# A change to a kernel

A Trainium2 kernel in raw Bass. Each change is traced through the code before it is run; then its result is given, and at the end why.

## The inputs

From the reference program:

~~~python
D_MODEL = 1024
BATCH = 1
SEQ = 1024
DEPTH = 1
DEC_BATCH = 1
DEC_SEQ = 64
PAST_LEN = 256
CHUNK = 64
MIX_WIDTH = D_MODEL
RWKV_WIDTH = MIX_WIDTH // 2
RWKV_HEAD = 64
RWKV_HEADS = RWKV_WIDTH // RWKV_HEAD
DECAY_LORA = 32
AAA_LORA = 32
GATE_LORA = 64
GLA_WIDTH = MIX_WIDTH - RWKV_WIDTH
GLA_HEADS = 4
GLA_DV = GLA_WIDTH // GLA_HEADS
GLA_DK = GLA_DV // 2
GLA_KEY_WIDTH = GLA_HEADS * GLA_DK
GLA_GATE_RANK = 16
GLA_TAU = 16.0
RWKV_PROJ = 3 * RWKV_WIDTH + DECAY_LORA + AAA_LORA + GATE_LORA
GLA_PROJ = 2 * GLA_KEY_WIDTH + GLA_WIDTH + GLA_GATE_RANK + GLA_WIDTH
IN_PROJ = RWKV_PROJ + GLA_PROJ
N_GROUPS = 4
EXPERTS_PER_GROUP = 4
N_EXPERTS = N_GROUPS * EXPERTS_PER_GROUP
TOP_K = 2
D_EXPERT = 512
RMS_EPS = 1e-6
LNX_EPS = 64e-5
kernel_name = "rwkv7_gla_hier_moe_streaming_step"
~~~

The reference program's inputs, by name, type and shape:

~~~text
x_prompt: float32 [1, 1024, 1024]
x_sample: float32 [1, 64, 1024]
c_prompt: float32 [1, 1024]
c_sample: float32 [1, 1024]
state_rwkv_shift: float32 [1, 1, 1664]
state_rwkv_wkv: float32 [1, 1, 8, 64, 64]
state_gla_kv: float32 [1, 1, 4, 64, 128]
w_ada: float32 [1, 1024, 6144]
b_ada: float32 [1, 6144]
norm1_g: float32 [1, 1024]
norm2_g: float32 [1, 1024]
w_in: float32 [1, 1024, 3216]
mu_shift: float32 [1, 1664]
w0: float32 [1, 512]
w_decay_up: float32 [1, 32, 512]
a0: float32 [1, 512]
w_a_up: float32 [1, 32, 512]
w_g_up: float32 [1, 64, 512]
k_k: float32 [1, 512]
k_a: float32 [1, 512]
r_k: float32 [1, 8, 64]
lnx_w: float32 [1, 512]
lnx_b: float32 [1, 512]
w_gla_gate_up: float32 [1, 16, 256]
b_gla_gate: float32 [1, 256]
gla_norm_g: float32 [1, 512]
w_out: float32 [1, 1024, 1024]
w_router_group: float32 [1, 1024, 4]
b_router_group: float32 [1, 4]
w_router_expert: float32 [1, 1024, 16]
b_router_expert: float32 [1, 16]
w_expert_gate: float32 [1, 16, 1024, 512]
w_expert_up: float32 [1, 16, 1024, 512]
w_expert_down: float32 [1, 16, 512, 1024]
w_ada_final: float32 [1024, 2048]
b_ada_final: float32 [2048]
normf_g: float32 [1024]
~~~

## The kernel

This version passes the check below. Parts that the changes do not touch are left out, as marked.

~~~python
from contextlib import ExitStack
import concourse.bass as bass
from concourse import mybir
F32 = mybir.dt.float32
I32 = mybir.dt.int32
U32 = mybir.dt.uint32
ALU = mybir.AluOpType
ACT = mybir.ActivationFunctionType
AX_X = mybir.AxisListType.X
P = 128
D = 1024
KT = D // P
SEQ = 1024
DEC = 64
# ... lines 15 to 18 left out
NJ = RW // P
# ... lines 20 to 24 left out
NB = (2 * T + NE * (P - 1)) // P
RMS_EPS, LNX_EPS = 1e-6, 64e-5
DECAY_SCALE = -0.6065306597126334
F_A, F_B, F_K, F_R, F_V, F_WG, F_BG = [NJ * i for i in range(7)]
# ... lines 29 to 42 left out
        def sb(name, shape, dt=F32):
            return ctx.enter_context(nc.sbuf_tensor(name, shape, dt))
# ... lines 45 to 55 left out
        psum = [banks[:, 512 * i:512 * i + 512] for i in range(8)]
        c = {
            "ident": sb("ident", [P, P]), "ones": sb("ones", [P, P]), "headones": sb("headones", [P, P]),
            "after": sb("after", [P, P]),
            "upto": sb("upto", [P, P]),
            "below": sb("below", [P, P]),
            "level": sb("level", [P, 7, P]),
# ... lines 63 to 87 left out
def need(eng, sem, value):
    if not isinstance(value, int) or value > 0:
        eng.wait_ge(sem, value)
def reg(eng, value):
    return value if isinstance(value, int) else eng.to_reg(value)
def modulation_block(nc, a, d, c, psum):
    with nc.cleanup_on_exit(), ExitStack() as ctx:
        def sem(name):
            return nc.alloc_semaphore(name=name)
        def sb(name, shape, dt=F32):
            return ctx.enter_context(nc.sbuf_tensor(name, shape, dt))
# ... lines 99 to 160 left out
        def _(sp):
            sp.dma_start(cs[0:1, :], a["c_prompt"]).then_inc(c_loaded, 16)
            sp.dma_start(cs[1:2, :], a["c_sample"]).then_inc(c_loaded, 16)
            def columns(u, src, bias, at):
                sp.dma_start(W[:, u], src[:, :, bass.ds(at, 1024)]).then_inc(w_loaded[u], 16)
                for q in range(4):
                    sp.dma_start(brow[32 * q:32 * q + 32, u, :], bias[:, bass.ds(at + 256 * q, 256)].to_broadcast([32, 256])).then_inc(w_loaded[u], 16)
# ... lines 168 to 195 left out
        def _(pool):
# ... lines 197 to 206 left out
            nc.gpsimd.affine_select(out=c["ident"][:, :], in_=c["ones"][:, :], pattern=[[1, P]], compare_op=ALU.is_equal,
                                    fill=0.0, base=0, channel_multiplier=-1).then_inc(ident_made, 1)
            nc.gpsimd.affine_select(out=c["after"][:, :], in_=c["ones"][:, :], pattern=[[1, P]], compare_op=ALU.is_gt,
                                    fill=0.0, base=0, channel_multiplier=-1).then_inc(ident_made, 1)
            nc.gpsimd.affine_select(out=c["upto"][:, :], in_=c["ones"][:, :], pattern=[[1, P]], compare_op=ALU.is_ge,
                                    fill=0.0, base=0, channel_multiplier=-1).then_inc(ident_made, 1)
            nc.gpsimd.affine_select(out=c["below"][:, :], in_=c["ones"][:, :], pattern=[[1, P]], compare_op=ALU.is_equal,
                                    fill=0.0, base=1, channel_multiplier=-1).then_inc(ident_made, 1)
# ... lines 215 to 224 left out
        def _(pe):
# ... lines 226 to 231 left out
            pe.transpose(psum[7][:, 0:NPAR], prow[0:NPAR, :], c["ident"][0:NPAR, 0:NPAR]).then_inc(p_turned, 1)
# ... lines 233 to 249 left out
            def step(g, u):
                before = reg(pe, g - 1)
                pe.wait_ge(ident_made, 1)
                pe.wait_ge(w_loaded[u], reg(pe, 40 * (g - u) + 80))
# ... lines 254 to 264 left out
        def _(act):
# ... lines 266 to 273 left out
            nc.scalar.copy(c["par"][:, :], psum[7][:, 0:NPAR]).then_inc(p_read, 1)
# ... lines 275 to 279 left out
            def evacuate(n, m):
                need(act, x_turned[0], n + 1)
                nc.scalar.copy(xT[:, 0:4, bass.ds(n * P, m)], bank4(x_b[0])[:, :, 0:m]).then_inc(x_read[0], 1)
# ... lines 283 to 300 left out
        def _(dve):
# ... lines 302 to 317 left out
            for k in range(7):
                nc.vector.tensor_tensor(c["level"][:, k, :], ge[:, k, :], ge[:, k + 1, :], ALU.subtract).then_inc(mask_step, 1)
            nc.vector.tensor_tensor(c["below"][:, :], c["below"][:, :], odd[:, :], ALU.mult).then_inc(mask_step, 1)
# ... lines 321 to 342 left out
def projection_block(nc, a, d, c, banks):
    with nc.cleanup_on_exit(), ExitStack() as ctx:
        sems = {}
        def sg(name):
            if name not in sems:
                sems[name] = nc.alloc_semaphore(name=name)
            return sems[name]
        def sb(name, shape, dt=F32):
            return ctx.enter_context(nc.sbuf_tensor(name, shape, dt))
# ... lines 352 to 364 left out
        out = {n: sb("out_" + n, [P, T]) for n in "ABKRWG"}
# ... lines 366 to 465 left out
        def _(pe):
# ... lines 467 to 503 left out
            def pair_of_heads(p):
# ... lines 505 to 512 left out
                for dst, slot, count, read, reads in (
# ... lines 514 to 518 left out
                    project(pe, dst, W[slot]).then_inc(sg(slot + "_done"), 1)
# ... lines 520 to 522 left out
        def _(act):
# ... lines 524 to 528 left out
            def take(n, src, done, index):
                need(act, sg(n + "_mixed"), done * 2)
                nc.scalar.copy(raw[n][:, 1:SEQ + 1], src[:, X1]).then_inc(sg(n + "_read"), 1)
                nc.scalar.copy(raw[n][:, SEQ + 2:], src[:, X2]).then_inc(sg(n + "_read"), 1)
                nc.scalar.copy(raw[n][:, SEQ + 1:SEQ + 2], sh[:, index]).then_inc(sg(n + "_before"), 1)
            act.wait_ge(sg("v_done"), 1)
            nc.scalar.copy(raw["v"][:, 1:SEQ + 1], B[:, X1]).then_inc(sg("lora_read"), 1)
            nc.scalar.copy(raw["v"][:, SEQ + 2:], B[:, X2]).then_inc(sg("lora_read"), 1)
            nc.scalar.copy(raw["v"][:, SEQ + 1:SEQ + 2], sh[:, 12:13]).then_inc(sg("lora_read"), 1)
            act.wait_ge(sg("lora_mixed"), 2)
            nc.scalar.activation(lora[0:32, :], kk[0:32, :], ACT.Tanh).then_inc(sg("lora_made"), 1)
            nc.scalar.copy(lora[32:64, :], kk[32:64, :]).then_inc(sg("lora_made"), 1)
            nc.scalar.activation(lora[64:128, :], kk[64:128, :], ACT.Sigmoid).then_inc(sg("lora_made"), 1)
            def features(j):
# ... lines 543 to 551 left out
                nc.scalar.copy(gate[:, :], A).then_inc(sg("g_read"), 1)
# ... lines 553 to 580 left out
            nc.scalar.copy(dg[:, :], A[0:GR, :]).then_inc(sg("dg_made"), 1)
            def pair_of_heads(p):
# ... lines 583 to 600 left out
                nc.scalar.copy(out["A"][:, :], A).then_inc(sg("made_A"), 1)
                need(act, sg("k_done"), NJ + 2 + 2 * p)
                need(act, sg("stored_B"), 16 * (NJ + p))
                nc.scalar.copy(out["B"][:, :], B).then_inc(sg("made_B"), 1)
                for i, (src, done, buf, name, before) in enumerate(((A, sg("r_done"), t1, "og0", "made_W"), (B, sg("v_done"), t2, "og1", "made_G"))):
# ... lines 606 to 608 left out
                    nc.scalar.activation(buf[:, :], src, ACT.Exp, scale=-1.0).then_inc(sg(name + "_exp"), 1)
                    need(act, sg(name + "_exp"), p + 1)
                    nc.scalar.activation(buf[:, :], buf[:, :], ACT.Ln, bias=1.0).then_inc(sg(name + "_log"), 1)
                    need(act, sg(name + "_log"), p + 1)
                    nc.scalar.activation(buf[:, :], buf[:, :], ACT.Exp, scale=-1.0).then_inc(sg(name + "_sig"), 1)
# ... lines 614 to 616 left out
        def _(dve):
# ... lines 618 to 624 left out
            def token_mix(n, dst, mu, done, index, step):
                r = raw[n]
                nc.vector.tensor_tensor(df[:, X1], r[:, 0:SEQ], r[:, 1:SEQ + 1], ALU.subtract).then_inc(sg("df_made"), 1)
                nc.vector.tensor_tensor(df[:, X2], r[:, SEQ + 1:T + 1], r[:, SEQ + 2:T + 2], ALU.subtract).then_inc(sg("df_made"), 1)
# ... lines 629 to 631 left out
                nc.vector.scalar_tensor_tensor(dst[:, X1], df[:, X1], mu, r[:, 1:SEQ + 1], ALU.mult, ALU.add).then_inc(sg(done), 1)
                nc.vector.scalar_tensor_tensor(dst[:, X2], df[:, X2], mu, r[:, SEQ + 2:], ALU.mult, ALU.add).then_inc(sg(done), 1)
            def centre(i):
# ... lines 635 to 639 left out
                nc.vector.tensor_tensor(tiles(b), tiles(b), mid[:, 0:NP].unsqueeze(2).to_broadcast([P, NP, P]), ALU.subtract).then_inc(sg("b_centred"), 1)
                nc.vector.tensor_scalar(b[:, X2], b[:, X2], mid[:, NP:NT], None, ALU.subtract).then_inc(sg("b_centred"), 1)
# ... lines 642 to 650 left out
            def features(j):
# ... lines 652 to 657 left out
                nc.vector.tensor_tensor(sig_w[:, :], b[:, :], sig_w[:, :], ALU.subtract).then_inc(sg("prev_made"), 1)
# ... lines 659 to 709 left out
            def pair_of_heads(p):
# ... lines 711 to 715 left out
                nc.vector.tensor_tensor(df[:, :], df[:, :], sig_a[:, :], ALU.subtract).then_inc(sg("la_made"), 1)
# ... lines 717 to 742 left out
def recurrence_block(nc, a, o, d, c, psum):
    with nc.cleanup_on_exit(), ExitStack() as ctx:
        sems = {}
        def sg(name):
            if name not in sems:
                sems[name] = nc.alloc_semaphore(name=name)
            return sems[name]
        def sb(name, shape, dt=F32):
# ... lines 751 to 758 stand in the diff
        G, Gs = sb("G", [P, 2, P]), sb("Gs", [P, 4, P])
        Ys, yrs, Os, ors = [sb(n, [P, NJ, P]) for n in ("Ys", "yrs", "Os", "ors")]
        yT = sb("yT", [P, KT, P])
        w_out = sb("w_out", [P, KT, D])
        wr = sb("wr", [P, KT, NG + NE])
# ... lines 764 to 770 left out
        st = sb("st", [P, 4])
        x_all = [a["x_prompt"].rearrange("a t d -> (a t) d"), a["x_sample"].rearrange("a t d -> (a t) d")]
        feat = d["feat"].rearrange("(f p) t -> p f t", p=P)
        GATE, SCALE, SHIFT = 0, 1, 2
        block = ctx.enter_context(nc.Block())
# ... lines 776 to 782 stand in the diff
            return sg(f"{kind}lv{g}_{event}")
        def wl(eng, what, k, g, n):
            per, off = COUNT[what]
# ... lines 786 to 791 stand in the diff
                eng.wait_ge(level_of(what, g), per * n)
        def four(buf, g, m):
            return buf[0:m, g, :].rearrange("p (a b) -> p a b", a=4)[:, :, 0:m]
        def four_b(bank, m):
# ... lines 796 to 803 stand in the diff
            return 6 if m == P else 5
        def steps(eng, front, back):
            front(0, 0, P, 0, 1)
            with eng.Fori(0, 3) as k:
                for u in (1, 0):
# ... lines 809 to 812 left out
        def _(sp):
            sp.dma_start(w_out[:, :, :], a["w_out"].rearrange("l (k p) n -> p (l k) n", p=P)).then_inc(sg("w_out_loaded"), 16)
            for r in range(2):
                for i, at in ((GATE, 2), (SCALE, 4), (SHIFT, 3)):
                    sp.dma_start(rows[:, r, i, :], d["mod"][r:r + 1, at * D:(at + 1) * D].to_broadcast([P, D])).then_inc(sg("rows_loaded"), 16)
            sp.dma_start(h2[:, :], a["norm2_g"].to_broadcast([P, D])).then_inc(sg("rows_loaded"), 16)
            sp.dma_start(wr[:, :, 0:NG], a["w_router_group"].rearrange("l (k p) n -> p (l k) n", p=P)).then_inc(sg("router_loaded"), 16)
            sp.dma_start(wr[:, :, NG:], a["w_router_expert"].rearrange("l (k p) n -> p (l k) n", p=P)).then_inc(sg("router_loaded"), 16)
            sp.dma_start(rbias[:, 0:NG], a["b_router_group"].to_broadcast([P, NG])).then_inc(sg("router_loaded"), 16)
            sp.dma_start(rbias[:, NG:], a["b_router_expert"].to_broadcast([P, NE])).then_inc(sg("router_loaded"), 16)
# ... lines 823 to 831 left out
            def front(n, u, m, n0, n1, x_src=x_all[0]):
# ... lines 833 to 835 left out
                cols = bass.ds(n * P, m)
                for lo, hi in ((0, 16), (16, 28), (28, 40)):
                    sp.dma_start(feats[u][:, lo:hi, 0:m], feat[:, lo:hi, cols]).then_inc(sg(f"feats{u}_loaded"), 16)
# ... lines 839 to 860 left out
        def _(pe):
            def turn(bank, src, m, n1, name):
                for j in range(src.shape[1]):
                    mm = pe.transpose(bank[0:m, j * P:(j + 1) * P], src[:, j, 0:m], ident[:, :])
                mm.then_inc(sg(name), 1)
            def scores(bank, lhs, rhs, g, m, name):
                for i in range(4):
# ... lines 868 to 877 stand in the diff
                    w(pe, "Y_read", n0)
                    pe.matmul(psum[7][:, :], headones[:, :], Ys[:, :, :].rearrange("p a b -> p (a b)"), start=True, stop=True).then_inc(sg("mu_done"), 1)
                def gvar():
                    w(pe, "O_squared", n0)
                    w(pe, "mu_read", n0)
                    pe.matmul(psum[7][:, :], ones[:, :], ors[:, :, :].rearrange("p a b -> p (a b)"), start=True, stop=True).then_inc(sg("gvar_done"), 1)
                def var():
# ... lines 885 to 887 left out
                def wo(half):
                    def run():
# ... lines 890 to 897 left out
                        mm.then_inc(sg(f"wo{half}_done"), 1)
                    return run
                def ht(half):
                    def run():
# ... lines 902 to 904 left out
                        for q in range(4):
                            mm = pe.transpose(b_[:, q * P:q * P + m], h2[0:m, (4 * half + q) * P:(4 * half + q + 1) * P], ident[0:m, 0:m])
                        mm.then_inc(sg(f"ht{half}_done"), 1)
# ... lines 908 to 914 left out
                    mm.then_inc(sg("rt_done"), 1)
                return {"mu": mu, "gvar": gvar, "var": var, "wo0": wo(0), "wo1": wo(1), "ht0": ht(0), "ht1": ht(1), "rt": rt}
            def front(n, u, m, n0, n1):
                F = feats[u]
                fA, fB, fK, fR, fV = [F[:, f:f + NJ, :] for f in (F_A, F_B, F_K, F_R, F_V)]
# ... lines 920 to 934 stand in the diff
                    elif name == "TB":
                        w(pe, "G_read", n0)
                        turn(psum[6], fB, m, n1, "TB_done")
                    elif name == "TV":
                        w(pe, "TB_read", n1)
                        turn(psum[6], fV, m, n1, "TV_done")
                    elif name == "TK":
                        w(pe, "TV_read", n1)
                        turn(psum[6], fK, m, n1, "TK_done")
                    elif name == "MT0":
                        w(pe, "TK_read", n1)
                        scores(psum[6], fK, fA, 0, m, "MT0_done")
# ... lines 947 to 957 stand in the diff
                        w(pe, "x1_made", 2 * n)
                        scores(psum[6], fK, fR, 0, m, "RKT0_done")
                    elif name == "RKT1":
                        w(pe, "RBT1_read", n1)
                        scores(psum[7], fK, fR, 1, m, "RKT1_done")
                    elif name == "ATT":
                        w(pe, "RKT0_read", n1)
                        for hh in (0, 2, 1, 3):
                            j, q = head(hh)
# ... lines 967 to 971 left out
                        mm.then_inc(sg("ATT_done"), 1)
                    elif name == "TGV":
                        w(pe, "RKT1_read", n1)
                        turn(psum[7], fGV, m, n1, "TGV_done")
# ... lines 976 to 982 stand in the diff
                        for names in fill[2 * k - 2:]:
                            for name in names:
# ... lines 985 to 1003 stand in the diff
                w(pe, "MT0_read", n1)
                w(pe, "MT1_read", n1)
                w(pe, "TV_read", n1)
                w(pe, "TKI_read", n1)
                w(pe, "ht1_read", n0)
                for h in range(8):
                    j, q = head(h)
                    g, i = h % 2, h // 2
                    if h % 2 == 0:
                        pe.matmul(psum[6][0:m, P * j:P * j + P], fA[:, j, 0:m], Ss[:, j, :], start=True, stop=False)
                    mm = pe.matmul(psum[6][0:m, 64 * h:64 * h + 64], MT[0:m, g, i * P:i * P + m], tV[0:m, 64 * h:64 * h + 64], start=False, stop=g == 1)
                mm.then_inc(sg("G_done"), 1)
                w(pe, "TGV_read", n1)
                wl(pe, "T_made", last(m) - 1, 0, n)
                for hh in range(4):
                    j, q = head(hh)
# ... lines 1020 to 1057 left out
                mm.then_inc(sg("Y_done"), 1)
            def turn_state(i):
                pe.wait_ge(sg("S_made"), 8 + i)
# ... lines 1061 to 1068 left out
            wl(pe, "TT_made", 6, 1, 7)
            for j in range(NJ):
                mm = pe.transpose(psum[5][:, j * 64:(j + 1) * 64], state_in[0:64, j * P:(j + 1) * P], ident[0:64, 0:64])
# ... lines 1072 to 1078 left out
            for name in ("mu", "gvar", "var", "wo0", "wo1", "ht0", "ht1", "rt"):
                bk[name]()
        @block.gpsimd
        def _(pool):
            nc.gpsimd.memset(eps[:, 0:1], LNX_EPS).then_inc(sg("eps_made"), 1)
            nc.gpsimd.memset(eps[:, 1:2], RMS_EPS).then_inc(sg("eps_made"), 1)
            nc.gpsimd.memset(S[:, :, :], 0.0).then_inc(sg("zero_states"), 1)
# ... lines 1086 to 1100 stand in the diff
        def _(act):
            nc.scalar.preload_act_table_set("natural_log_exp_and_others")
            act.wait_ge(sg("eps_made"), 2)
            def flat(t):
                return t[:, :, :].rearrange("p a b -> p (a b)")
            def rsqrt(out, src, scale, e, m, ready, name, count):
                nc.scalar.activation(out, src, ACT.Ln, scale=scale, bias=eps[0:m, e:e + 1]).then_inc(sg(ready), 1)
                w(act, ready, count)
                nc.scalar.activation(out, out, ACT.Exp, scale=-0.5).then_inc(sg(name), 1)
            def back(n0, m):
# ... lines 1111 to 1113 left out
                def gvar():
                    w(act, "gvar_done", n0)
                    rsqrt(flat(ors), psum[7][:, :], 1.0 / P, 1, P, "gvar_read", "gr_made", n0)
                def var():
# ... lines 1118 to 1124 left out
                def ht(half):
                    w(act, f"ht{half}_done", n0)
                    nc.scalar.copy(h2T[:, 4 * half:4 * half + 4, 0:m], psum[7 - half][:, :].rearrange("p (a b) -> p a b", a=4)[:, :, 0:m]).then_inc(sg(f"ht{half}_read"), 1)
                return yc, gvar, var, norm, ht
            def front(n, u, m, n0, n1):
                first = isinstance(n, int) and n == 0
                if not isinstance(n, int):
                    back.n2 = act.to_reg(2 * n)
                yc, gvar, var, norm, ht = back(n0, P)
                def take(bank, dst, name, free=None, scale=1.0):
                    if free:
                        w(act, free, n0)
                    w(act, name + "_done", n1)
                    nc.scalar.activation(dst, bank, ACT.Copy, scale=scale).then_inc(sg(name + "_read"), 1)
                def xk(k):
                    for g in range(2):
                        wl(act, "X_done", k, g, n)
                        if k > 1:
# ... lines 1143 to 1149 stand in the diff
                take(psum[6][0:m, :], tV[0:m, :], "TV", "Y_done")
                first or gvar()
# ... lines 1152 to 1157 stand in the diff
                first or norm()
                take(psum[7][0:m, :], tGV[0:m, :], "TGV", "O_done")
                take(psum[6][0:m, 0:256], tKI[0:m, :], "TKI", "U_done")
                first or ht(0)
                if m == P:
# ... lines 1163 to 1165 left out
                take(psum[6][0:m, :], Gn[0:m, :], "G", None, -1.0)
                w(act, "SU_done", n0)
                w(act, "yg_made", n0)
                take(psum[3][:, :].rearrange("p (a b) -> p a b", a=4)[:, :, 0:m], Os[:, :, 0:m], "O")
                w(act, "O_read", n1)
                nc.scalar.activation(ors[:, :, 0:m], Os[:, :, 0:m], ACT.Square).then_inc(sg("O_squared"), 1)
                take(psum[7][0:m, :], SA[0:m, :], "SA", "Y_done")
                w(act, "yr_made", n0)
                take(psum[1][:, :].rearrange("p (a b) -> p a b", a=4)[:, :, 0:m], Ys[:, :, 0:m], "Y")
            def turned(i):
                act.wait_ge(sg("S_turned"), i + 1)
                nc.scalar.copy(wkv[:, i, :], psum[4][0:64, :]).then_inc(sg("wkv_turned"), 1)
# ... lines 1178 to 1181 left out
            yc, gvar, var, norm, ht = back(9, DEC)
            for stage in (yc, gvar, var, norm):
# ... lines 1184 to 1186 left out
        @block.vector
        def _(dve):
            dve.sem_inc(sg("x1_stored"), 1)
            dve.sem_inc(sg("h2_stored"), 1)
            dve.wait_ge(sg("rows_loaded"), 112)
# ... lines 1192 to 1198 stand in the diff
                w(dve, free, n0) if isinstance(free, str) else wl_before(dve, "C_made", g, free[0])
                nc.vector.tensor_tensor(four(dst, g, m), four_b(bank, m), mask(mk, m), ALU.mult).then_inc(sg(name + "_read"), 1)
            def back(n, u, m, r, n0):
                F = feats[1 - u]
                def mu():
# ... lines 1204 to 1217 left out
                def add(half):
                    cols = slice(512 * half, 512 * half + 512)
                    w(dve, f"wo{half}_done", n0)
                    w(dve, "x1_stored", 16 * (n - 1) + 1)
                    nc.vector.tensor_tensor(x1[0:m, cols], psum[6 + half][0:m, :], rows[0:m, r, GATE, cols], ALU.mult).then_inc(sg(f"gated{half}"), 1)
                    w(dve, f"gated{half}", n0)
                    w(dve, "x_loaded", 16 * n)
                    nc.vector.tensor_tensor(x1[0:m, cols], x1[0:m, cols], x[0:m, cols], ALU.add).then_inc(sg("x1_made"), 1)
# ... lines 1226 to 1232 left out
                    w(dve, "rt_done", n0)
                    nc.vector.tensor_tensor(c["logits"][0:m, bass.ds(n - 1, 1), :].rearrange("p a b -> p (a b)"), psum[7][0:m, 0:NG + NE], rbias[0:m, :], ALU.add).then_inc(sg("rt_read"), 1)
                return mu, yg, yr, add, norm, rt
            def front(n, u, m, n0, n1):
                first = isinstance(n, int) and n == 0
# ... lines 1238 to 1255 stand in the diff
                    q = slice(64 * v, 64 * v + 64)
                    nc.vector.tensor_tensor(Ss[q, :, q], S[q, :, :], c["decay_mid"][q, :, at].to_broadcast([64, NJ, 64]), ALU.mult).then_inc(sg("Ss_made"), 1)
                w(dve, "O_done", n0)
                w(dve, "G_made", n0)
                for v in range(2):
                    q = slice(64 * v, 64 * v + 64)
                    nc.vector.tensor_tensor(Gs[q, v::2, :], G[q, :, :], c["gla_mid"][q, :, at].to_broadcast([64, 2, P]), ALU.mult).then_inc(sg("Gs_made"), 1)
# ... lines 1263 to 1275 stand in the diff
                masked("MT0", psum[6], MT, 0, "after", m, n0, n1, "G_done")
                masked("MT1", psum[7], MT, 1, "after", m, n0, n1, "G_done")
                first or yr()
                masked("RBT0", psum[6], RBT, 0, "upto", m, n0, n1, "Y_done")
                masked("RBT1", psum[7], RBT, 1, "upto", m, n0, n1, "Y_done")
# ... lines 1281 to 1284 left out
                masked("RKT0", psum[6], RKT, 0, "upto", m, n0, n1, "Y_done")
                masked("RKT1", psum[7], RKT, 1, "upto", m, n0, n1, "Y_done")
                w(dve, "ATT_done", n1)
                w(dve, "O_done", n0)
                nc.vector.tensor_tensor(ATT[0:m, :].rearrange("p (a b) -> p a b", a=4)[:, :, 0:m], four_b(psum[6], m), mask("upto", m), ALU.mult).then_inc(sg("ATT_read"), 1)
# ... lines 1290 to 1299 left out
                nc.vector.tensor_tensor(G[:, :, :], G[:, :, :], c["gla_end"][:, :, at].to_broadcast([P, 2, P]), ALU.mult).then_inc(sg("G_made"), 1)
# ... lines 1301 to 1305 left out
                nc.vector.tensor_tensor(S[:, :, :], S[:, :, :], c["decay_end"][:, :, at].to_broadcast([P, NJ, 64]), ALU.mult).then_inc(sg("S_made"), 1)
# ... lines 1307 to 1320 left out
            mu, yg, yr, add, norm, rt = back(9, 1, DEC, 1, 9)
# ... lines 1322 to 1329 left out
def experts_block(nc, a, d, c, psum):
    with nc.cleanup_on_exit(), ExitStack() as ctx:
        sems = {}
        def sg(name):
            if name not in sems:
                sems[name] = nc.alloc_semaphore(name="moe_" + name)
            return sems[name]
        def sb(name, shape, dt=F32):
            return ctx.enter_context(nc.sbuf_tensor("moe_" + name, shape, dt))
        ident, ones, after, logits = c["ident"], c["ones"], c["after"], c["logits"]
# ... lines 1340 to 1377 left out
        def w(eng, name, value):
            if not isinstance(value, int) or value > 0:
                eng.wait_ge(sg(name), value)
        def blocks(eng, step, passed=None):
            eng.wait_ge(sg("block_expert_made"), 2)
            last = eng.value_load(block_expert[0:1, NB:NB + 1], min_val=0, max_val=NB // 2 - 1)
# ... lines 1384 to 1394 left out
        def _(sp):
            sp.wait_ge(sg("zero_made"), 2)
            sp.dma_start(plan_rows, zero[:, :]).then_inc(sg("plan_zeroed"), 16)
            def step(b, u):
# ... lines 1399 to 1401 left out
                sp.dma_start(wg[:, u], gate[:, bass.ds(e, 1)].rearrange("p e k n -> p (e k) n")).then_inc(sg(f"gate{u}_loaded"), 16)
                w(sp, "up_done", before)
                sp.dma_start(wu[:, u], up[:, bass.ds(e, 1)].rearrange("p e k n -> p (e k) n")).then_inc(sg(f"up{u}_loaded"), 16)
                w(sp, "down1_done", before)
                sp.dma_start(wd[:, u], down[:, bass.ds(e, 1)].rearrange("p e k n -> p (e k) n")).then_inc(sg(f"down{u}_loaded"), 16)
# ... lines 1407 to 1414 left out
        def _(pool):
# ... lines 1416 to 1430 left out
            def step(b, u):
# ... lines 1432 to 1437 left out
                pool.indirect_dma_start(out=xg[:, u, :], out_offset=None, in_=d["h2"],
                                        in_offset=bass.IndirectOffsetOnAxis(ap=idx[:, u:u + 1], axis=0)).then_inc(sg(f"x{u}_loaded"), 16)
            blocks(pool, step)
        @block.tensor
        def _(pe):
            pe.wait_ge(sg("either_made"), 1)
            flat = either[:, :, :, :].rearrange("p n g e -> p (n g e)")
            pe.matmul(psum[0][:, 0:NT * NE], after[:, :], flat, start=True, stop=True).then_inc(sg("ranked"), 1)
            pe.matmul(psum[1][:, 0:NT * NE], ones[:, :], flat, start=True, stop=True).then_inc(sg("counted"), 1)
            def turn_x(b, u, h):
                pe.wait_ge(sg(f"x{u}_loaded"), 8 * (b + 2 - u))
# ... lines 1449 to 1451 left out
                mm.then_inc(sg(f"xT{h}_done"), 1)
            def gate_up(b, u, b1):
                pe.wait_ge(sg("xT0_read"), b1)
                pe.wait_ge(sg("xT1_read"), b1)
                for name, wt, bank, used in (("gate", wg, psum[0], "gate_read"), ("up", wu, psum[1], "hid_made")):
                    pe.wait_ge(sg(f"{name}{u}_loaded"), 8 * (b + 2 - u))
# ... lines 1458 to 1460 left out
                    mm.then_inc(sg(f"{name}_done"), 1)
# ... lines 1462 to 1467 left out
            def down_rows(b, u, b1):
                w(pe, "hT_read", b1)
                pe.wait_ge(sg(f"down{u}_loaded"), 8 * (b + 2 - u))
                for h in range(2):
# ... lines 1472 to 1474 left out
                    mm.then_inc(sg(f"down{h}_done"), 1)
# ... lines 1476 to 1484 left out
            last = blocks(pe, step)
# ... lines 1486 to 1489 left out
        def _(act):
# ... lines 1491 to 1495 left out
            def down_read(b, u, b1):
                w(act, f"y{u}_stored", 8 * (b - u))
                for h in range(2):
                    act.wait_ge(sg("plan_loaded"), 16)
                    act.wait_ge(sg(f"down{h}_done"), b1)
                    nc.scalar.activation(yrow[:, u, 512 * h:512 * h + 512], psum[5 + h][:, :], ACT.Copy,
                                         scale=plan[:, bass.ds(b, 1), 1].bitcast(F32)).then_inc(sg(f"down{h}_read"), 1)
# ... lines 1503 to 1505 left out
            def step(b, u):
# ... lines 1507 to 1509 left out
                nc.scalar.copy(xT[:, u, 0:4, :], psum[3][:, :].rearrange("p (a b) -> p a b", a=4)).then_inc(sg("xT0_read"), 1)
# ... lines 1511 to 1516 left out
            last = blocks(act, step)
            down_read(2 * last + 1, 1, act.to_reg(2 * last + 2))
            for u in range(2):
                act.wait_ge(sg(f"y{u}_stored"), 16 * last + 16)
            act.sem_inc(sg("all_stored"), 1)
        @block.vector
        def _(dve):
            done = [0]
            def then(op):
                done[0] += 1
                op.then_inc(sg("route_step"), 1)
                dve.wait_ge(sg("route_step"), done[0])
# ... lines 1529 to 1543 left out
            V.tensor_tensor(lg[:, :, :], logits[:, :, 0:NG], wide(gmax[:, :], E4), ALU.subtract).then_inc(sg("lg_shifted"), 1)
# ... lines 1545 to 1549 left out
            V.tensor_tensor(le[:, :, :], le[:, :, :], wide(emax[:, :], E4), ALU.subtract).then_inc(sg("le_shifted"), 1)
# ... lines 1551 to 1624 left out
            last = blocks(dve, step)
            h_read(dve.to_reg(2 * last + 1), dve.to_reg(2 * last + 2))
def combine_block(nc, a, o, d, c):
    with nc.cleanup_on_exit(), ExitStack() as ctx:
        sems = {}
        def sg(name):
            if name not in sems:
                sems[name] = nc.alloc_semaphore(name="final_" + name)
            return sems[name]
        def sb(name, shape, dt=F32):
            return ctx.enter_context(nc.sbuf_tensor("final_" + name, shape, dt))
# ... lines 1636 to 1646 left out
        def w(eng, name, value):
            if not isinstance(value, int) or value > 0:
                eng.wait_ge(sg(name), value)
# ... lines 1650 to 1658 left out
        def _(sp):
            for r in range(2):
                for i, at in ((GATE, 5), (SCALE, 7), (SHIFT, 6)):
                    sp.dma_start(rows[:, r, i, :], d["mod"][r:r + 1, at * D:(at + 1) * D].to_broadcast([P, D])).then_inc(sg("rows_loaded"), 16)
            sp.dma_start(normf[:, :], a["normf_g"].rearrange("(l n) -> l n", l=1).to_broadcast([P, D])).then_inc(sg("rows_loaded"), 16)
# ... lines 1664 to 1666 left out
            def step(n, u, m, n0, n1):
                before = reg(sp, n - 1)
                w(sp, "out_scaled", before)
                sp.dma_start(x[0:m, u, :], d["x1"][bass.ds(n * P, m), :]).then_inc(sg(f"x{u}_loaded"), 16)
# ... lines 1671 to 1673 left out
        def _(pool):
            nc.gpsimd.memset(eps[:, :], RMS_EPS).then_inc(sg("eps_made"), 1)
            def step(n, u, m, n0, n1):
# ... lines 1677 to 1679 left out
                for i, y in enumerate((y1, y2)):
                    pool.wait_ge(sg("eps_made"), 1)
                    pool.wait_ge(sg("idx_made"), n1)
                    pool.indirect_dma_start(out=y[0:m, u, :], out_offset=None, in_=d["y"],
                                            in_offset=bass.IndirectOffsetOnAxis(ap=idx[0:m, u, i:i + 1], axis=0)).then_inc(sg(f"y{u}_loaded"), 16)
            tiles(pool, step)
        @block.scalar
        def _(act):
            nc.scalar.preload_act_table_set("natural_log_exp_and_others")
            act.wait_ge(sg("eps_made"), 1)
# ... lines 1690 to 1705 left out
        def _(dve):
# ... lines 1707 to 1711 left out
            def head(n, u, m, n0, n1):
                r = 0 if m == P else 1
                dve.wait_ge(sg(f"y{u}_loaded"), 16 * (n + 2 - u))
                V.tensor_tensor(y1[0:m, u, :], y1[0:m, u, :], y2[0:m, u, :], ALU.add).then_inc(sg("y_summed"), 1)
                dve.wait_ge(sg("y_summed"), n1)
                V.tensor_tensor(y1[0:m, u, :], y1[0:m, u, :], rows[0:m, r, GATE, :], ALU.mult).then_inc(sg("y_gated"), 1)
                dve.wait_ge(sg(f"x{u}_loaded"), 8 * (n + 2 - u))
                dve.wait_ge(sg("y_gated"), n1)
                V.tensor_tensor(x[0:m, u, :], x[0:m, u, :], y1[0:m, u, :], ALU.add).then_inc(sg("x2_made"), 1)
# ... lines 1721 to 1751 left out
~~~

## The check

Each version is built for the chip and then run in the instruction-level simulator with its race detector on. The run must end, and the outputs must be finite and agree with the reference within bounds. A version can fail by a data race, a semaphore race, a deadlock, NaN or inf, wrong values, a read of memory that it has not written, or a refusal by the build. The simulator fills memory that was never written with NaN and refuses most reads of bytes that still belong to an earlier tile.

## Change 1, to the kernel above

~~~diff
--- before.py
+++ after.py
@@ -751,8 +751,11 @@
             return ctx.enter_context(nc.sbuf_tensor("mixer_" + name, shape, dt))
         ident, ones, headones = c["ident"], c["ones"], c["headones"]
         feats = [sb(f"feats{u}", [P, F_TILES, P]) for u in range(2)]
-        LT, TI, TT, XX, MT, RBT, RKT = [sb(n, [P, 2, 512]) for n in ("LT", "TI", "TT", "XX", "MT", "RBT", "RKT")]
-        LTm = sb("LTm", [P, 2, 2, 512])
+        TT, MT, RBT, RKT = [sb(n, [P, 2, 512]) for n in ("TT", "MT", "RBT", "RKT")]
+        Ld, TId, TTd, XX = sb("Ld", [P, 2, P]), sb("TId", [P, 2, P]), sb("TTd", [P, 2, P]), sb("XX", [P, 2, 256])
+        Cd = sb("Cd", [P, 2, 2, P])
+        LS, TI64 = sb("LS", [P, 2, 384]), sb("TI64", [64, 2, 4, 64])
+        dmask = sb("dmask", [P, 8, 32])
         ATT, tB, tK, tV, tGV, Gn, SA = [sb(n, [P, 512]) for n in ("ATT", "tB", "tK", "tV", "tGV", "Gn", "SA")]
         tKI = sb("tKI", [P, 256])
         S, Ss = sb("S", [P, NJ, 64]), sb("Ss", [P, NJ, P])
@@ -776,7 +779,7 @@
         def w(eng, name, value):
             if not isinstance(value, int) or value > 0:
                 eng.wait_ge(sg(name), value)
-        COUNT = {"X_done": (6, 0), "X_read": (6, 0), "C_made": (6, 0), "T_made": (6, 1), "TT_made": (7, 1),
+        COUNT = {"X_done": (6, 0), "X_read": (6, 0), "C_made": (4, 0), "T_made": (6, 1), "TT_made": (7, 1),
                  "Y_done": (5, 0), "YT_done": (6, 0)}
         def level_of(what, g):
             kind, event = what.split("_")
@@ -786,6 +789,9 @@
             value = per * n + (k + off)
             if not isinstance(value, int) or value > 0:
                 eng.wait_ge(level_of(what, g), value)
+        def lv(what, k, g, n):
+            per, off = COUNT[what]
+            return level_of(what, g), per * n + (k + off)
         def wl_before(eng, what, g, n):
             per, off = COUNT[what]
             if not isinstance(n, int) or n > 0:
@@ -796,8 +802,17 @@
             return bank[0:m, :].rearrange("p (a b) -> p a b", a=4)[:, :, 0:m]
         def mask(name, m):
             return over4(c[name][0:m, 0:m])
-        def level(k, m):
-            return c["level"][0:m, k:k + 1, 0:m].to_broadcast([m, 4, m])
+        def diag(buf, g, m):
+            return buf[0:m, g, 0:P].rearrange("p (a b) -> p a b", a=4)
+        def diag_b(bank, m):
+            return bank[0:m, 0:P].rearrange("p (a b) -> p a b", a=4)
+        def rows32(v, b):
+            return v[32 * b:32 * b + 32]
+        def dm(i, m):
+            return dmask[0:m, i:i + 1, :].to_broadcast([m, 4, 32])
+        AFTER, BELOW, IDENT = 5, 6, 7
+        def full(g):
+            return TT[:, g, :].rearrange("p (a b) -> p a b", a=4)
         def head(h):
             return h // 2, slice(64 * (h % 2), 64 * (h % 2) + 64)
         def last(m):
@@ -868,10 +883,67 @@
                     j, q = head(2 * i + g)
                     mm = pe.matmul(bank[0:m, i * P:i * P + m], lhs[q, j, 0:m], rhs[q, j, 0:m], start=True, stop=True)
                 mm.then_inc(sg(name), 1)
-            def product(bank, lhs, rhs, m, done):
+            def diag_scores(bank, lhs, rhs, g, m, name):
                 for i in range(4):
-                    mm = pe.matmul(bank[0:m, i * P:i * P + m], lhs[0:m, i * P:i * P + m], rhs[0:m, i * P:i * P + m], start=True, stop=True)
+                    j, q = head(2 * i + g)
+                    for b in range(m // 32):
+                        t = slice(32 * b, 32 * b + 32)
+                        mm = pe.matmul(bank[t, 32 * i:32 * i + 32], lhs[q, j, t], rhs[q, j, t], start=True, stop=True)
+                mm.then_inc(sg(name), 1)
+            def sibling_scores(bank, lhs, rhs, g, m, name):
+                for i in range(4):
+                    j, q = head(2 * i + g)
+                    for b in range(0, m // 32, 2):
+                        mm = pe.matmul(bank[32 * b:32 * b + 32, 32 * i:32 * i + 32], lhs[q, j, 32 * b:32 * b + 32],
+                                       rhs[q, j, 32 * b + 32:32 * b + 64], start=True, stop=True)
+                    if m == P:
+                        mm = pe.matmul(bank[0:64, P + 64 * i:P + 64 * i + 64], lhs[q, j, 0:64], rhs[q, j, 64:P], start=True, stop=True)
+                mm.then_inc(sg(name), 1)
+            def tile_product(done, pieces):
+                for out_, lhs, rhs in pieces:
+                    mm = pe.matmul(out_, lhs, rhs, start=True, stop=True)
                 mm.then_inc(done, 1)
+            def heads32(m, bank, lhs, rhs):
+                for i in range(4):
+                    cols = slice(32 * i, 32 * i + 32)
+                    for b in range(m // 32):
+                        t = slice(32 * b, 32 * b + 32)
+                        yield bank[t, cols], lhs[t, cols], rhs[t, cols]
+            def T_left(g, i, b):
+                return TI64[0:32, g, i, 0:32] if b == 0 else TId[64:96, g, 32 * i:32 * i + 32]
+            def x_product(k, g, m):
+                if k < 5:
+                    yield from heads32(m, psum[g], Cd[:, k % 2, g, :], TId[:, g, :])
+                for i in range(4):
+                    cols = slice(32 * i, 32 * i + 32)
+                    if k == 5:
+                        for b in range(0, m // 32, 2):
+                            yield rows32(psum[g], b + 1)[:, cols], rows32(LS, b)[:, g, cols], T_left(g, i, b)
+                    elif k == 6:
+                        yield psum[g][64:P, 64 * i:64 * i + 64], LS[0:64, g, P + 64 * i:P + 64 * i + 64], TI64[:, g, i, :]
+            def y_product(k, g, m):
+                if k < 5:
+                    yield from heads32(m, psum[2 + 2 * g], TTd[:, g, :], XX[:, g, :])
+                else:
+                    for i in range(4):
+                        cols = slice(32 * i, 32 * i + 32)
+                        yield psum[2 + 2 * g][32:64, cols], full(g)[32:64, i, 32:64], XX[32:64, g, cols]
+            def yt_product(k, g, m):
+                if k < 5:
+                    yield from heads32(m, psum[3 + 2 * g], XX[:, g, :], TTd[:, g, :])
+                for i in range(4):
+                    cols = slice(32 * i, 32 * i + 32)
+                    if k == 5:
+                        for b in range(0, m // 32, 2):
+                            t = slice(32 * b + 32, 32 * b + 64)
+                            yield rows32(psum[3 + 2 * g], b)[:, cols], XX[t, g, cols], full(g)[t, i, t]
+                    elif k == 6:
+                        yield psum[3 + 2 * g][0:64, 64 * i:64 * i + 64], XX[64:P, g, 64 * i:64 * i + 64], full(g)[64:P, i, 64:P]
+            def ready(*waits):
+                waits = [(s_, reg(pe, value)) for s_, value in waits if not isinstance(value, int) or value > 0]
+                pe.wait_ge(sg("eps_made"), 2)
+                for s_, value in waits:
+                    pe.wait_ge(s_, value)
             def back(n0, nm, m):
                 def mu():
                     w(pe, "SA_read", n0)
@@ -920,15 +992,18 @@
                 fQD, fKI, fGV = F[:, F_QD:F_QD + 2, :], F[:, F_KI:F_KI + 2, :], F[:, F_GV:F_GV + 4, :]
                 back.n1 = n1
                 bk = back(n0, None, P) if not (isinstance(n, int) and n == 0) else {}
-                w(pe, f"feats{u}_loaded", 24 * (n + 2 - u))
-                w(pe, "S_made", n0)
-                scores(psum[0], fB, fA, 0, m, "LT0_done")
+                loaded = 24 * (n + 2 - u)
+                ready((sg(f"feats{u}_loaded"), loaded), (sg("S_made"), n0))
+                diag_scores(psum[0], fB, fA, 0, m, "LT0_done")
+                ready()
                 w(pe, "Y_read", n0)
-                scores(psum[1], fB, fA, 1, m, "LT1_done")
+                diag_scores(psum[1], fB, fA, 1, m, "LT1_done")
+                ready()
                 w(pe, "G_made", n0)
-                scores(psum[2], fA, fB, 0, m, "L0_done")
+                diag_scores(psum[2], fA, fB, 0, m, "L0_done")
+                ready()
                 w(pe, "O_squared", n0)
-                scores(psum[3], fA, fB, 1, m, "L1_done")
+                diag_scores(psum[3], fA, fB, 1, m, "L1_done")
                 def filler(name):
                     if name in bk:
                         bk[name]()
@@ -947,11 +1022,16 @@
                     elif name == "MT1":
                         w(pe, "var_read", n0)
                         scores(psum[7], fK, fA, 1, m, "MT1_done")
+                    elif name in ("LS0", "LS1"):
+                        g = int(name[2])
+                        ready()
+                        w(pe, f"MT{g}_read", n1)
+                        sibling_scores(psum[6 + g], fB, fA, g, m, f"LS{g}_done")
                     elif name == "RBT0":
-                        w(pe, "MT0_read", n1)
+                        w(pe, "LS0_read", n1)
                         scores(psum[6], fB, fR, 0, m, "RBT0_done")
                     elif name == "RBT1":
-                        w(pe, "MT1_read", n1)
+                        w(pe, "LS1_read", n1)
                         scores(psum[7], fB, fR, 1, m, "RBT1_done")
                     elif name == "RKT0":
                         w(pe, "RBT0_read", n1)
@@ -976,7 +1056,7 @@
                     elif name == "TKI":
                         w(pe, "ATT_read", n1)
                         turn(psum[6], fKI, m, n1, "TKI_done")
-                fill = [["TB", "mu"], ["TV", "gvar"], ["TK", "var"], ["MT0", "MT1"], ["RBT0", "RBT1"], ["wo0"],
+                fill = [["TB", "mu"], ["TV", "gvar"], ["TK", "var"], ["MT0", "MT1"], ["LS0", "LS1"], ["RBT0", "RBT1", "wo0"],
                         ["wo1"], ["RKT0", "RKT1"], ["ATT", "TGV"], ["TKI", "ht0"], ["ht1"], ["rt"]]
                 for k in range(1, 7):
                     if m == DEC and k == 6:
@@ -985,19 +1065,17 @@
                                 filler(name)
                         continue
                     for g in range(2):
-                        wl(pe, "T_made", k - 1, g, n)
-                        wl(pe, "C_made", k, g, n)
-                        product(psum[g], LTm[:, k % 2, g, :], TI[:, g, :], m, level_of("X_done", g))
+                        ready(lv("T_made", k - 1, g, n), lv("C_made", k, g, n) if k < 5 else (sg(f"LS{g}_read"), n1))
+                        tile_product(level_of("X_done", g), x_product(k, g, m))
                     for name in fill[2 * k - 2]:
                         filler(name)
                     for g in range(2):
-                        wl(pe, "X_read", k, g, n)
-                        wl(pe, "TT_made", k - 1, g, n)
+                        ready(lv("X_read", k, g, n), lv("TT_made", k - 1, g, n))
                         if k < last(m):
-                            product(psum[2 + 2 * g], TT[:, g, :], XX[:, g, :], m, level_of("Y_done", g))
+                            tile_product(level_of("Y_done", g), y_product(k, g, m))
                         if k == 1 and g == 0:
-                            wl(pe, "T_made", 0, 1, n)
-                        product(psum[3 + 2 * g], XX[:, g, :], TT[:, g, :], m, level_of("YT_done", g))
+                            ready(lv("T_made", 0, 1, n))
+                        tile_product(level_of("YT_done", g), yt_product(k, g, m))
                     for name in fill[2 * k - 1]:
                         filler(name)
                 w(pe, "Ss_made", 2 * n + 2)
@@ -1086,15 +1164,18 @@
             nc.gpsimd.memset(G[:, :, :], 0.0).then_inc(sg("zero_states"), 1)
             nc.gpsimd.memset(Ss[:, :, :], 0.0).then_inc(sg("zero_states"), 1)
             nc.gpsimd.memset(Gs[:, :, :], 0.0).then_inc(sg("zero_states"), 1)
+            nc.gpsimd.memset(TT[:, :, :], 0.0).then_inc(sg("zero_states"), 1)
+            nc.gpsimd.memset(TI64[:, :, :, :], 0.0).then_inc(sg("zero_states"), 1)
+            pool.wait_ge(sg("dmask_made"), 16)
             def front(n, u, m, n0, n1):
-                for k in range(1, last(m) + 1):
+                for k in range(1, 5):
                     for g in range(2):
                         w(pool, f"LT{g}_read", n1)
                         if k > 2:
                             wl(pool, "X_done", k - 2, g, n)
                         else:
                             wl(pool, "X_done", k - 2, g, n)
-                        nc.gpsimd.tensor_tensor(four(LTm[:, k % 2], g, m), four(LT, g, m), level(k, m), ALU.mult).then_inc(level_of("C_made", g), 1)
+                        nc.gpsimd.tensor_tensor(diag(Cd[:, k % 2], g, m), diag(Ld, g, m), dm(k, m), ALU.mult).then_inc(level_of("C_made", g), 1)
             steps(pool, front, None)
             front(8, 0, DEC, 8, 9)
         @block.scalar
@@ -1143,7 +1224,10 @@
                             wl(act, "YT_done", k - 1, g, n)
                         else:
                             wl_before(act, "YT_done", g, n)
-                        nc.scalar.copy(four(XX, g, m), four_b(psum[g], m)).then_inc(level_of("X_read", g), 1)
+                        if k < 6:
+                            nc.scalar.copy(XX[0:m, g, 0:P], psum[g][0:m, 0:P]).then_inc(level_of("X_read", g), 1)
+                        else:
+                            nc.scalar.copy(XX[64:P, g, :], psum[g][64:P, 0:256]).then_inc(level_of("X_read", g), 1)
                 xk(1)
                 take(psum[6][0:m, :], tB[0:m, :], "TB", "SU_done")
                 first or yc()
@@ -1152,6 +1236,9 @@
                 xk(2)
                 take(psum[6][0:m, :], tK[0:m, :], "TK", "SU_done")
                 first or var()
+                for g in range(2):
+                    wl_before(act, "X_done", g, n)
+                    take(psum[6 + g][0:96, 0:384], LS[0:96, g, :], f"LS{g}")
                 xk(3)
                 xk(4)
                 xk(5)
@@ -1192,7 +1279,13 @@
             for r in range(2):
                 nc.vector.scalar_tensor_tensor(rows[:, r, SCALE, :], rows[:, r, SCALE, :], 1.0, h2[:, :], ALU.add, ALU.mult).then_inc(sg("rows_made"), 1)
             dve.wait_ge(sg("rows_made"), 2)
-            dve.wait_ge(sg("zero_states"), 4)
+            for b in range(4):
+                t = slice(32 * b, 32 * b + 32)
+                nc.vector.tensor_copy(dmask[t, 0:5, :], c["level"][t, 0:5, t]).then_inc(sg("dmask_made"), 1)
+                for i, v in ((AFTER, c["after"]), (BELOW, c["below"]), (IDENT, ident)):
+                    nc.vector.tensor_copy(dmask[t, i, :], v[t, t]).then_inc(sg("dmask_made"), 1)
+            dve.wait_ge(sg("zero_states"), 6)
+            dve.wait_ge(sg("dmask_made"), 16)
             dve.wait_ge(sg("router_loaded"), 64)
             def masked(name, bank, dst, g, mk, m, n0, n1, free):
                 w(dve, name + "_done", n1)
@@ -1238,18 +1331,20 @@
                 mu, yg, yr, add, norm, rt = back(n, u, P, 0, n0)
                 at = bass.ds(n, 1)
                 for g in range(2):
-                    masked(f"LT{g}", psum[g], LT, g, "after", m, n0, n1, (n,))
+                    w(dve, f"LT{g}_done", n1)
+                    wl_before(dve, "C_made", g, n)
+                    nc.vector.tensor_tensor(diag(Ld, g, m), diag_b(psum[g], m), dm(AFTER, m), ALU.mult).then_inc(sg(f"LT{g}_read"), 1)
                 for g in range(2):
                     w(dve, f"L{g}_done", n1)
                     wl_before(dve, "X_done", g, n)
-                    nc.vector.tensor_tensor(four(TI, g, m), four_b(psum[2 + g], m), mask("below", m), ALU.mult).then_inc(sg(f"L{g}_masked"), 1)
+                    nc.vector.tensor_tensor(diag(TId, g, m), diag_b(psum[2 + g], m), dm(BELOW, m), ALU.mult).then_inc(sg(f"L{g}_masked"), 1)
                     w(dve, f"LT{g}_read", n1)
                     w(dve, "SA_done", n0)
-                    nc.vector.tensor_tensor(four(TT, g, m), four(LT, g, m), level(0, m), ALU.mult).then_inc(sg(f"LT{g}_masked"), 1)
+                    nc.vector.tensor_tensor(diag(TTd, g, m), diag(Ld, g, m), dm(0, m), ALU.mult).then_inc(sg(f"LT{g}_masked"), 1)
                     w(dve, f"L{g}_masked", n1)
-                    nc.vector.tensor_tensor(four(TI, g, m), mask("ident", m), four(TI, g, m), ALU.subtract).then_inc(level_of("T_made", g), 1)
+                    nc.vector.tensor_tensor(diag(TId, g, m), dm(IDENT, m), diag(TId, g, m), ALU.subtract).then_inc(level_of("T_made", g), 1)
                     w(dve, f"LT{g}_masked", n1)
-                    nc.vector.tensor_tensor(four(TT, g, m), mask("ident", m), four(TT, g, m), ALU.subtract).then_inc(level_of("TT_made", g), 1)
+                    nc.vector.tensor_tensor(diag(TTd, g, m), dm(IDENT, m), diag(TTd, g, m), ALU.subtract).then_inc(level_of("TT_made", g), 1)
                 w(dve, "Y_done", n0)
                 w(dve, "S_made", n0)
                 for v in range(2):
@@ -1263,13 +1358,35 @@
                 first or mu()
                 def update(k):
                     for g in range(2):
+                        y, yt = psum[2 + 2 * g], psum[3 + 2 * g]
+                        sub = lambda out_, in_, bank: nc.vector.tensor_tensor(out_, in_, bank, ALU.subtract)
+                        minus = lambda out_, bank: nc.vector.tensor_scalar(out_, bank, -1.0, None, ALU.mult)
                         if k < last(m):
                             wl(dve, "Y_done", k, g, n)
                             wl(dve, "T_made", k - 1, g, n)
-                            nc.vector.tensor_tensor(four(TI, g, m), four(TI, g, m), four_b(psum[2 + 2 * g], m), ALU.subtract).then_inc(level_of("T_made", g), 1)
+                            if k < 4:
+                                op = sub(diag(TId, g, m), diag(TId, g, m), diag_b(y, m))
+                            elif k == 4:
+                                for b in range(min(m // 32, 3)):
+                                    t = slice(32 * b, 32 * b + 32)
+                                    op = sub(TI64[t, g, :, t] if b < 2 else diag(TId, g, P)[t], diag(TId, g, P)[t], diag_b(y, P)[t])
+                            else:
+                                op = minus(TI64[32:64, g, :, 0:32], diag_b(y, P)[32:64])
+                            op.then_inc(level_of("T_made", g), 1)
                         wl(dve, "YT_done", k, g, n)
                         wl(dve, "TT_made", k - 1, g, n)
-                        nc.vector.tensor_tensor(four(TT, g, m), four(TT, g, m), four_b(psum[3 + 2 * g], m), ALU.subtract).then_inc(level_of("TT_made", g), 1)
+                        if k < 4:
+                            op = sub(diag(TTd, g, m), diag(TTd, g, m), diag_b(yt, m))
+                        elif k == 4:
+                            for b in range(m // 32):
+                                t = slice(32 * b, 32 * b + 32)
+                                op = sub(full(g)[t, :, t], diag(TTd, g, P)[t], diag_b(yt, P)[t])
+                        elif k == 5:
+                            for b in range(0, m // 32, 2):
+                                op = minus(full(g)[32 * b:32 * b + 32, :, 32 * b + 32:32 * b + 64], diag_b(yt, P)[32 * b:32 * b + 32])
+                        else:
+                            op = minus(full(g)[0:64, :, 64:P], yt[0:64, 0:256].rearrange("p (a b) -> p a b", a=4))
+                        op.then_inc(level_of("TT_made", g), 1)
                 update(1)
                 first or yg()
                 update(2)
~~~

### Trace

1. Hunks in order.
 - Buffers: LT, TI and LTm go. Ld, TId, TTd, Cd (32-wide blocks), a smaller XX, LS [P,2,384], TI64 [64,2,4,64] and dmask [P,8,32] arrive; TT stays.
 - COUNT: `C_made` goes from 6 to 4 per chunk.
 - Helpers: `lv`, `diag`, `dm`, `full`, `rows32`.
 - PE: `diag_scores`, `sibling_scores`, block products, `ready`, the LS0/LS1 fillers; RBT moves one filler later.
 - Pool: two memsets, a `dmask_made` wait of 16, Cd for k=1..4.
 - ACT: new X copies and LS takes.
 - DVE: dmask copies, block initialisation, `update`.

2. Space. Per partition, LT, TI and LTm free 4+4+8 KiB and XX shrinks by 2 KiB. Ld, TId, TTd take 1 KiB each, Cd 2, LS 3, TI64 2, dmask 1: 11 KiB added against 18 freed. The total falls.

3. Start-up. Do the counts fit, and can Pool and DVE block each other? The dmask loop has 4 blocks with one level copy and three others, each incrementing: 16, matching both waits. zero_states gains TT and TI64, giving 6. Pool does all six memsets before `pool.wait_ge(sg("dmask_made"), 16)`, and DVE does the copies before its wait for 6. No cycle. dmask slots 0..4 and 5, 6, 7 are all filled on all four quadrants before use.

4. Level counts for m=128. X_done: k=1..6, six. T_made: one initial plus updates k=1..5, six. TT_made: one plus six, seven. YT_done six, Y_done k=1..5 five. C_made: Pool makes four, PE uses `lv("C_made", k, g, n) if k < 5`, so at n=2, k=4 it waits for 12, which Pool's third chunk reaches. DVE's `wl_before(dve, "C_made", g, n)` uses 4n. At chunk 8 (DEC) k=5 needs no Y, since `k < last(m)` is false with last 5, and DVE skips T_made equally. The counts agree.

5. Does the new order of fillers deadlock? In k=3, PE issues X products (T_made 2, C_made 3), then LS0/LS1 after MT0_read and MT1_read. DVE reaches the MT masks straight after `update(2)`. ACT then takes LS, then does xk(3). PE's Y products of k=3 need X_read 3 and TT_made 2, both available, and afterwards RBT0 issues. DVE, waiting in `masked("RBT0"...)`, is released without update(3) being needed earlier. RBT0 waits for LS0_read, already given. The wo0 filler follows RBT1, keeping its order on banks 6 and 7. `yr`'s body is left out; its ACT inputs come from stages ahead of the LS takes or from the previous chunk as far as printed. No cycle appears.

6. Is the LS take, `psum[6 + g][0:96, 0:384]`, reading unwritten PSUM? sibling_scores writes rows 0:32 and 64:96 in columns 0:128, and rows 0:64 in 128:384. Rows 32:64 (columns 0:128) and 64:96 (columns 128:384) are not written by it. `scores(psum[6], fK, fA, 0, m, "MT0_done")` and its twin filled the whole banks at m=128 just before. The Trainium skill's PSUM page says start flags clear bits, not data, so old finite scores remain. At DEC, rows 64:96 hold older chunks' values. X products use LS only at [0:32], [64:96] columns 0:128, and [0:64] columns 128 on, all fresh. The next writer, RBT, waits on LS_read.

7. LS reuse: readers are X products k=5 and 6 of the prior chunk. ACT's `wl_before(act, "X_done", g, n)` waits for 6n, covering both. For k=5 PE waits `(sg(f"LS{g}_read"), n1)`; k=6 is later on the same queue.

8. Arithmetic at k=5: LS block b gives the transposed lower block, so X = L21·T11 lands in rows 32(b+1). T_left is TI64[0:32] for b=0 and TId[64:96] for b=2; update(4) writes those, with b<2 into TI64 and b=2 into TId. yt forms XXᵀ·TT22 into rows 32b, then `minus` puts it in full(g)[32b.., 32b+32..]. y writes rows 32:64, becoming TI64[32:64, :, 0:32]. At k=6, LS[0:64] against TI64 fills rows 64:128, columns 0:256; XX copies exactly these; yt gives [0:64], stored at full(g)[0:64, :, 64:P]. Both lower-left halves of TT, and TI64[0:32, 32:64], remain zero from the memsets. The full inverse results.

9. Stale X: at k=5 ACT copies all [0:m, 0:P], though only odd blocks are new. Other rows hold k=4's products, finite, and y/yt read only blocks 1 and 3.

10. Reuse across chunks. TId and TI64: DVE waits X_done 6n before the new TId, and TI64 is written later on that queue. TTd and TT: `w(dve, "SA_done", n0)`. Cd: Pool waits X_done k-2, so slot 1 at k=3 waits for k=1's product; at k=1 the value 6n-1 is past k=3 of the prior chunk. XX: xk waits YT_done k-1, and yt follows y on PE. psum[3] for yt k=1, g=0 still waits `lv("T_made", 0, 1, n)`, which follows DVE's read of L1.

11. PE tiles. Operand starts are 0/32/64/96, with equal contraction rows for both operands. Could different row tiles hit one bank and quadrant together? heads32 keeps row tile b on quadrant b; diag_scores keeps one 64-row half per bank. yt k=5 sends row 32 to quadrant 0 and row 96 to quadrant 2; the k=4 writes there were consumed first, through TT_made 4. Outputs stay in one bank: 384 columns at most.

12. Only the last DVE op of update(4) increments, after up to four ops. Does that leave the earlier ones unordered for PE? The PSUM page calls the VectorE queue strict FIFO, and the vector page says the next op, if it is held, does not start until the pipe empties. It also says the drain is no visibility fence for a following op, but PE waits for the last op's increment. Each of these ops starts in another quadrant than its predecessor, which the vector page's model holds until earlier ones finish. This closes on the semaphore that the last op raises, which in a strict FIFO queue covers the earlier ones; a residual doubt stays.

13. DVE operands: each subtraction has one SBUF and one PSUM input on the same partitions. dmask and TId products begin at partition 0. Pool touches only SBUF.

14. `ready` turns each value into a register before its waits, and its extra `eps_made` wait for 2 is a level never lowered. Many registers are made; the builder's limit is not printed, so no fault can be laid there.

15. Weighing: no missing order, count or value was found. The riskiest access is the multi-op update(4) feeding PE, closed by `op.then_inc(level_of("T_made", g), 1)` and `op.then_inc(level_of("TT_made", g), 1)` on the last ops together with the FIFO rule. The LS read of leftover PSUM is next, closed by the MT scores. The forecast is a pass.

Verdict before the run: it passes the check (chance of passing: 77 in 100).

### Result

The version passed the check.

## Why change 1 passed

A near version failed with a data race:

~~~text
RaceCondition: Serialization hazard (Pool instruction with Q7 core 2 writing SBUF partitions 32-47 then Pool instruction with Q7 core 0 writing SBUF partitions 32-47): the earlier instruction is Pool instruction #103 and engine Pool is only synchronized with Pool instructions through #95 when the current instruction issues; two Q7 cores both reading, or both writing, the same 16 SBUF partitions at the same time can corrupt data and hang the Pool engine (seen on trn2 hardware). Make the Pool engine wait for the earlier instruction's completion before it issues the current one.
Earlier instruction:
[cut]
~~~

From that version to this one (the hunks that bear on the fault; 4 others are left out):

~~~diff
--- before.py
+++ after.py
@@ -1171,9 +1167,4 @@
             nc.gpsimd.memset(TT[:, :, :], 0.0).then_inc(sg("zero_states"), 1)
             nc.gpsimd.memset(TI64[:, :, :, :], 0.0).then_inc(sg("zero_states"), 1)
-            for b in range(4):
-                t = slice(32 * b, 32 * b + 32)
-                nc.gpsimd.tensor_copy(dmask[t, 0:5, :], c["level"][t, 0:5, t]).then_inc(sg("dmask_made"), 1)
-                for i, v in ((AFTER, c["after"]), (BELOW, c["below"]), (IDENT, ident)):
-                    nc.gpsimd.tensor_copy(dmask[t, i, :], v[t, t]).then_inc(sg("dmask_made"), 1)
             pool.wait_ge(sg("dmask_made"), 16)
             def front(n, u, m, n0, n1):
@@ -1289,4 +1280,9 @@
                 nc.vector.scalar_tensor_tensor(rows[:, r, SCALE, :], rows[:, r, SCALE, :], 1.0, h2[:, :], ALU.add, ALU.mult).then_inc(sg("rows_made"), 1)
             dve.wait_ge(sg("rows_made"), 2)
+            for b in range(4):
+                t = slice(32 * b, 32 * b + 32)
+                nc.vector.tensor_copy(dmask[t, 0:5, :], c["level"][t, 0:5, t]).then_inc(sg("dmask_made"), 1)
+                for i, v in ((AFTER, c["after"]), (BELOW, c["below"]), (IDENT, ident)):
+                    nc.vector.tensor_copy(dmask[t, i, :], v[t, t]).then_inc(sg("dmask_made"), 1)
             dve.wait_ge(sg("zero_states"), 6)
             dve.wait_ge(sg("dmask_made"), 16)
~~~

The easiest place to break was the making of `dmask`. Four of its quadrants start at partitions 0, 32, 64 and 96, and the passing version fills them on DVE with `nc.vector.tensor_copy(dmask[t, 0:5, :], c["level"][t, 0:5, t])`. Pool only waits: `pool.wait_ge(sg("dmask_made"), 16)`.

The near version ran the same sixteen copies as `nc.gpsimd.tensor_copy`, straight after Pool's memsets and with no wait between them. Q7 cores count from the operand's start partition. A memset from partition 0 gives partitions 32-47 to core 2; a copy with `t = slice(32 * b, 32 * b + 32)` and b=1 gives them to core 0. The message reports exactly that: core 2, then core 0, both writing 32-47. Pool #103 was the earlier instruction, and Pool was synchronised only through #95. The pair is likely the `TT` or `TI64` memset and the first b=1 copy; the message does not name them.

The deciding rule is in the message. The Trainium skill's GPSIMD page adds that consecutive Pool instructions are no barrier between cores. In the passing version Pool's printed operands here start at partition 0: the memsets, and `diag(Cd[:, k % 2], g, m)` through `buf[0:m, ...]`. Each core keeps the same partitions.

On a chip. No chip run of this version is shown, and a pass in the simulator leaves that open.

The trace in hindsight. The forecast was right. Steps 4 to 10 carry it: the counts, order, stale reads and reuse recount correctly. The real Pool risk was not tested: step 3 checks only the counts, the filling of the slots and a cycle, and step 13 stops at "Pool touches only SBUF", without the start partitions.

Step 13 is false in "each subtraction has one SBUF and one PSUM input": per g, the two IDENT subtractions read `dmask` with `TId` or `TTd`, two SBUF inputs, both from partition 0.

Step 14 is false in "turns each value into a register": `reg` returns integers unchanged, as in chunks 0 and 8.

The pass settles step 14's register doubt for this build and step 12's doubt for the simulator only. Step 5's remark on `yr` rested on left-out lines.

To carry over. When per-quadrant work is placed on Pool, write down the start partition of neighbouring Pool operands: unsynchronised instructions with different starts can put two Q7 cores on the same 16 partitions, while equal starts keep each core on its own.
